# Rework of the dt projection (packed split weights, evacuation before the phase boundary) and of the first out-projection's opening and prelude schedule

A Trainium2 kernel in raw Bass, reviewed for correctness before it was run.

## The reference

~~~python
import math
import jax, jax.numpy as jnp
from jax import lax
import numpy as np
D_MODEL = 1024
BATCH = 1
SEQ = 1024
DEPTH = 1
DEC_BATCH = 8
DEC_SEQ = 4
PAST_LEN = 8192
PAGE_SIZE = 128
D_RG = D_MODEL
RG_BLOCKS = 8
RG_BLOCK_W = D_RG // RG_BLOCKS
RG_C = 8.0
CONV_W = 4
D_SSD = D_MODEL
SSD_HEAD_DIM = 64
SSD_HEADS = D_SSD // SSD_HEAD_DIM
SSD_GROUPS = 2
SSD_STATE = 128
SSD_CHUNK = 128
D_SSD_CONV = D_SSD + 2 * SSD_GROUPS * SSD_STATE
D_XA = D_MODEL
MEM_HEADS = 4
MEM_HEAD_DIM = D_XA // MEM_HEADS
N_MEM = 256
D_MIX = D_RG + D_SSD + D_XA
IN_SIZES = (D_RG, D_RG, D_SSD_CONV, D_SSD, SSD_HEADS, D_XA, D_XA)
D_IN = sum(IN_SIZES)
DEEPNORM_ALPHA = (2 * DEPTH) ** 0.25
DEEPNORM_BETA = (8 * DEPTH) ** -0.25
LN_EPS = 1e-5
RMS_EPS = 1e-5
kernel_name = 'hymba_style_rglru_ssd_memxattn_step'
def _causal_conv(u, buf, w, b):
    seqlen = u.shape[1]
    up = jnp.concatenate([buf.astype(jnp.float32), u], axis=1)
    w = w.astype(jnp.float32)
    y = up[:, 0:seqlen] * w[0]
    for k in range(1, CONV_W):
        y = y + up[:, k:k + seqlen] * w[k]
    return y + b.astype(jnp.float32), up[:, -(CONV_W - 1):]
def _rg_lru(u, h0, w_a, b_a, w_i, b_i, lam):
    bsz, seqlen, _ = u.shape
    f32 = jnp.float32
    ub = u.reshape(bsz, seqlen, RG_BLOCKS, RG_BLOCK_W)
    r = jax.nn.sigmoid(jnp.einsum('blki,kij->blkj', ub, w_a.astype(f32)).reshape(bsz, seqlen, D_RG) + b_a.astype(f32))
    i = jax.nn.sigmoid(jnp.einsum('blki,kij->blkj', ub, w_i.astype(f32)).reshape(bsz, seqlen, D_RG) + b_i.astype(f32))
    log_a = -RG_C * r * jax.nn.softplus(-lam.astype(f32))
    a = jnp.exp(log_a)
    bterm = jnp.sqrt(-jnp.expm1(2.0 * log_a)) * (i * u)
    bterm = bterm.at[:, 0].add(a[:, 0] * h0.astype(f32))
    def combine(left, right):
        a1, b1 = left
        a2, b2 = right
        return a1 * a2, a2 * b1 + b2
    _, h = lax.associative_scan(combine, (a, bterm), axis=1)
    return h, h[:, -1]
def _ssd_chunked(x, dt, a, bmat, cmat, h0):
    bsz, seqlen = x.shape[:2]
    q = SSD_CHUNK if seqlen % SSD_CHUNK == 0 else seqlen
    c = seqlen // q
    hg = SSD_HEADS // SSD_GROUPS
    xs = (x * dt[..., None]).reshape(bsz, c, q, SSD_GROUPS, hg, SSD_HEAD_DIM)
    da = (dt * a).reshape(bsz, c, q, SSD_GROUPS, hg)
    bc = bmat.reshape(bsz, c, q, SSD_GROUPS, SSD_STATE)
    cc = cmat.reshape(bsz, c, q, SSD_GROUPS, SSD_STATE)
    acum = jnp.cumsum(da, axis=2)
    causal = jnp.tril(jnp.ones((q, q), dtype=bool))
    seg = acum[:, :, :, None] - acum[:, :, None, :]
    decay = jnp.exp(jnp.where(causal[None, None, :, :, None, None], seg, -jnp.inf))
    cb = jnp.einsum('bcign,bcjgn->bcijg', cc, bc)
    y_diag = jnp.einsum('bcijg,bcijgh,bcjghp->bcighp', cb, decay, xs)
    decay_to_end = jnp.exp(acum[:, :, -1:] - acum)
    chunk_states = jnp.einsum('bcjgn,bcjgh,bcjghp->bcghpn', bc, decay_to_end, xs)
    chunk_decay = jnp.exp(acum[:, :, -1])
    def step(h, inp):
        st, dec = inp
        return h * dec[..., None, None] + st, h
    h0g = h0.reshape(bsz, SSD_GROUPS, hg, SSD_HEAD_DIM, SSD_STATE)
    h_last, h_in = lax.scan(step, h0g, (jnp.moveaxis(chunk_states, 1, 0), jnp.moveaxis(chunk_decay, 1, 0)))
    h_in = jnp.moveaxis(h_in, 0, 1)
    y_off = jnp.einsum('bcign,bcghpn,bcigh->bcighp', cc, h_in, jnp.exp(acum))
    y = (y_diag + y_off).reshape(bsz, seqlen, SSD_HEADS, SSD_HEAD_DIM)
    return y, h_last.reshape(bsz, SSD_HEADS, SSD_HEAD_DIM, SSD_STATE)
def _layer(x, mem_k, mem_v, rg_buf, rg_h0, ssd_buf, ssd_h0, wl):
    (w_in, rg_conv_w, rg_conv_b, w_rg_a, b_rg_a, w_rg_i, b_rg_i, rg_lambda,
     ssd_conv_w, ssd_conv_b, ssd_dt_bias, ssd_a_log, ssd_d, ssd_norm_g,
     w_out, ln_g, ln_b) = wl
    f32 = jnp.float32
    bsz, seqlen, _ = x.shape
    xf = x.astype(f32)
    proj = xf @ w_in.astype(f32)
    offs = np.cumsum(IN_SIZES)[:-1].tolist()
    rg_x, rg_gate, ssd_xbc, ssd_z, ssd_dt, xa_q, xa_gate = jnp.split(proj, offs, axis=-1)
    rg_u, rg_buf_new = _causal_conv(rg_x, rg_buf, rg_conv_w, rg_conv_b)
    rg_h, rg_h_last = _rg_lru(rg_u, rg_h0, w_rg_a, b_rg_a, w_rg_i, b_rg_i, rg_lambda)
    rg_out = rg_h * jax.nn.silu(rg_gate)
    xbc, ssd_buf_new = _causal_conv(ssd_xbc, ssd_buf, ssd_conv_w, ssd_conv_b)
    xbc = jax.nn.silu(xbc)
    gn = SSD_GROUPS * SSD_STATE
    s_x = xbc[..., :D_SSD].reshape(bsz, seqlen, SSD_HEADS, SSD_HEAD_DIM)
    s_b = xbc[..., D_SSD:D_SSD + gn].reshape(bsz, seqlen, SSD_GROUPS, SSD_STATE)
    s_c = xbc[..., D_SSD + gn:].reshape(bsz, seqlen, SSD_GROUPS, SSD_STATE)
    dt = jax.nn.softplus(ssd_dt + ssd_dt_bias.astype(f32))
    a = -jnp.exp(ssd_a_log.astype(f32))
    s_y, ssd_h_last = _ssd_chunked(s_x, dt, a, s_b, s_c, ssd_h0.astype(f32))
    s_y = s_y + ssd_d.astype(f32)[:, None] * s_x
    s_y = s_y.reshape(bsz, seqlen, D_SSD) * jax.nn.silu(ssd_z)
    s_y = s_y.reshape(bsz, seqlen, SSD_GROUPS, D_SSD // SSD_GROUPS)
    s_y = s_y * lax.rsqrt(jnp.mean(s_y * s_y, axis=-1, keepdims=True) + RMS_EPS)
    ssd_out = s_y.reshape(bsz, seqlen, D_SSD) * ssd_norm_g.astype(f32)
    q = xa_q.reshape(bsz, seqlen, MEM_HEADS, MEM_HEAD_DIM)
    s = jnp.einsum('blhd,bmhd->bhlm', q, mem_k.astype(f32)) * (MEM_HEAD_DIM ** -0.5)
    pr = jax.nn.softmax(s, axis=-1)
    o = jnp.einsum('bhlm,bmhd->blhd', pr, mem_v.astype(f32)).reshape(bsz, seqlen, D_XA)
    xa_out = o * jax.nn.silu(xa_gate)
    mix = jnp.concatenate([rg_out, ssd_out, xa_out], axis=-1) @ w_out.astype(f32)
    res = DEEPNORM_ALPHA * xf + mix
    mu = jnp.mean(res, axis=-1, keepdims=True)
    var = jnp.mean(jnp.square(res - mu), axis=-1, keepdims=True)
    y = (res - mu) * lax.rsqrt(var + LN_EPS) * ln_g.astype(f32) + ln_b.astype(f32)
    od = x.dtype
    return y.astype(od), rg_buf_new.astype(od), rg_h_last.astype(od), ssd_buf_new.astype(od), ssd_h_last.astype(od)
def setup_inputs(seed: int = 0) -> dict:
    key = jax.random.key(seed)
    ks = jax.random.split(key, 32)
    f32 = jnp.float32
    def nrm(k, shape, scale=1.0):
        return jax.random.normal(k, shape, f32) * scale
    x_prompt = nrm(ks[0], (BATCH, SEQ, D_MODEL))
    x_sample = nrm(ks[1], (DEC_BATCH, DEC_SEQ, D_MODEL))
    mem_prompt = nrm(ks[2], (BATCH, N_MEM, D_MODEL))
    state_rg_conv = nrm(ks[3], (DEPTH, DEC_BATCH, CONV_W - 1, D_RG))
    state_rg_h = nrm(ks[4], (DEPTH, DEC_BATCH, D_RG), 0.5)
    state_ssd_conv = nrm(ks[5], (DEPTH, DEC_BATCH, CONV_W - 1, D_SSD_CONV))
    state_ssd_h = nrm(ks[6], (DEPTH, DEC_BATCH, SSD_HEADS, SSD_HEAD_DIM, SSD_STATE), 0.1)
    cache_mem_k = nrm(ks[7], (DEPTH, DEC_BATCH, N_MEM, MEM_HEADS, MEM_HEAD_DIM))
    cache_mem_v = nrm(ks[8], (DEPTH, DEC_BATCH, N_MEM, MEM_HEADS, MEM_HEAD_DIM), DEEPNORM_BETA)
    w_in = nrm(ks[9], (DEPTH, D_MODEL, D_IN), D_MODEL ** -0.5)
    rg_conv_w = nrm(ks[10], (DEPTH, CONV_W, D_RG), CONV_W ** -0.5)
    rg_conv_b = nrm(ks[11], (DEPTH, D_RG), 0.01)
    w_rg_a = nrm(ks[12], (DEPTH, RG_BLOCKS, RG_BLOCK_W, RG_BLOCK_W), RG_BLOCK_W ** -0.5)
    b_rg_a = nrm(ks[13], (DEPTH, D_RG), 0.01)
    w_rg_i = nrm(ks[14], (DEPTH, RG_BLOCKS, RG_BLOCK_W, RG_BLOCK_W), RG_BLOCK_W ** -0.5)
    b_rg_i = nrm(ks[15], (DEPTH, D_RG), 0.01)
    a0 = jax.random.uniform(ks[16], (DEPTH, D_RG), f32, 0.9, 0.999)
    rg_lambda = jnp.log(a0) - jnp.log1p(-a0)
    ssd_conv_w = nrm(ks[17], (DEPTH, CONV_W, D_SSD_CONV), CONV_W ** -0.5)
    ssd_conv_b = nrm(ks[18], (DEPTH, D_SSD_CONV), 0.01)
    dt0 = jnp.exp(jax.random.uniform(ks[19], (DEPTH, SSD_HEADS), f32, math.log(1e-3), math.log(1e-1)))
    ssd_dt_bias = dt0 + jnp.log(-jnp.expm1(-dt0))
    ssd_a_log = jnp.log(jax.random.uniform(ks[20], (DEPTH, SSD_HEADS), f32, 1.0, 16.0))
    ssd_d = 1.0 + nrm(ks[21], (DEPTH, SSD_HEADS), 0.1)
    ssd_norm_g = 1.0 + nrm(ks[22], (DEPTH, D_SSD), 0.1)
    w_mem_k = nrm(ks[23], (DEPTH, D_MODEL, D_XA), D_MODEL ** -0.5)
    w_mem_v = nrm(ks[24], (DEPTH, D_MODEL, D_XA), D_MODEL ** -0.5 * DEEPNORM_BETA)
    w_out = nrm(ks[25], (DEPTH, D_MIX, D_MODEL), D_MIX ** -0.5 * DEEPNORM_BETA)
    ln_g = 1.0 + nrm(ks[26], (DEPTH, D_MODEL), 0.1)
    ln_b = nrm(ks[27], (DEPTH, D_MODEL), 0.01)
    return {
        'x_prompt': x_prompt, 'x_sample': x_sample, 'mem_prompt': mem_prompt,
        'state_rg_conv': state_rg_conv, 'state_rg_h': state_rg_h,
        'state_ssd_conv': state_ssd_conv, 'state_ssd_h': state_ssd_h,
        'cache_mem_k': cache_mem_k, 'cache_mem_v': cache_mem_v,
        'w_in': w_in, 'rg_conv_w': rg_conv_w, 'rg_conv_b': rg_conv_b,
        'w_rg_a': w_rg_a, 'b_rg_a': b_rg_a, 'w_rg_i': w_rg_i, 'b_rg_i': b_rg_i,
        'rg_lambda': rg_lambda, 'ssd_conv_w': ssd_conv_w, 'ssd_conv_b': ssd_conv_b,
        'ssd_dt_bias': ssd_dt_bias, 'ssd_a_log': ssd_a_log, 'ssd_d': ssd_d,
        'ssd_norm_g': ssd_norm_g, 'w_mem_k': w_mem_k, 'w_mem_v': w_mem_v,
        'w_out': w_out, 'ln_g': ln_g, 'ln_b': ln_b,
    }
def reference(x_prompt, x_sample, mem_prompt, state_rg_conv, state_rg_h, state_ssd_conv,
              state_ssd_h, cache_mem_k, cache_mem_v, w_in, rg_conv_w, rg_conv_b, w_rg_a,
              b_rg_a, w_rg_i, b_rg_i, rg_lambda, ssd_conv_w, ssd_conv_b, ssd_dt_bias,
              ssd_a_log, ssd_d, ssd_norm_g, w_mem_k, w_mem_v, w_out, ln_g, ln_b):
    f32 = jnp.float32
    bp = x_prompt.shape[0]
    yp, ys = x_prompt, x_sample
    rgc_p, rgh_p, sc_p, sh_p, mk_p, mv_p = [], [], [], [], [], []
    rgc_s, rgh_s, sc_s, sh_s = [], [], [], []
    memf = mem_prompt.astype(f32)
    for l in range(DEPTH):
        wl = (w_in[l], rg_conv_w[l], rg_conv_b[l], w_rg_a[l], b_rg_a[l], w_rg_i[l], b_rg_i[l],
              rg_lambda[l], ssd_conv_w[l], ssd_conv_b[l], ssd_dt_bias[l], ssd_a_log[l], ssd_d[l],
              ssd_norm_g[l], w_out[l], ln_g[l], ln_b[l])
        mk = (memf @ w_mem_k[l].astype(f32)).reshape(bp, N_MEM, MEM_HEADS, MEM_HEAD_DIM)
        mv = (memf @ w_mem_v[l].astype(f32)).reshape(bp, N_MEM, MEM_HEADS, MEM_HEAD_DIM)
        yp, a1, a2, a3, a4 = _layer(
            yp, mk, mv,
            jnp.zeros((bp, CONV_W - 1, D_RG), f32), jnp.zeros((bp, D_RG), f32),
            jnp.zeros((bp, CONV_W - 1, D_SSD_CONV), f32),
            jnp.zeros((bp, SSD_HEADS, SSD_HEAD_DIM, SSD_STATE), f32), wl)
        rgc_p.append(a1); rgh_p.append(a2); sc_p.append(a3); sh_p.append(a4)
        mk_p.append(mk.astype(x_prompt.dtype)); mv_p.append(mv.astype(x_prompt.dtype))
        ys, b1, b2, b3, b4 = _layer(
            ys, cache_mem_k[l], cache_mem_v[l], state_rg_conv[l], state_rg_h[l],
            state_ssd_conv[l], state_ssd_h[l], wl)
        rgc_s.append(b1); rgh_s.append(b2); sc_s.append(b3); sh_s.append(b4)
    return (yp, ys,
            jnp.stack(rgc_p), jnp.stack(rgh_p), jnp.stack(sc_p), jnp.stack(sh_p),
            jnp.stack(mk_p), jnp.stack(mv_p),
            jnp.stack(rgc_s), jnp.stack(rgh_s), jnp.stack(sc_s), jnp.stack(sh_s))
_drawn_inputs = setup_inputs
def setup_inputs(seed=0):
    import zlib
    import numpy as np
    out = dict(_drawn_inputs(seed))
    spreads = {}
    factors = {'cache_mem_k': 7.162,
     'cache_mem_v': 5.625,
     'b_rg_a': 8.0,
     'b_rg_i': 8.0,
     'ssd_conv_b': 3.335,
     'ssd_d': 3.547,
     'ln_b': 6.262}
    for name, (base, spread) in spreads.items():
        noise = np.random.default_rng([zlib.crc32(name.encode()), seed]).standard_normal(out[name].shape)
        drawn = base * np.exp(spread * noise) if base else spread * noise
        out[name] = __import__('jax').numpy.asarray(drawn.astype(out[name].dtype))
    for name, factor in factors.items():
        out[name] = (out[name] * factor).astype(out[name].dtype)
    return out
~~~

## The kernel before

This version passed the check below.

Parts that the change does not touch are left out, as marked.

~~~python
from contextlib import ExitStack
import concourse.bass as bass
from concourse import mybir
import numpy as np
F32 = mybir.dt.float32
F32R = mybir.dt.float32r
ALU = mybir.AluOpType
ACT = mybir.ActivationFunctionType
AX = mybir.AxisListType
P = 128
D = 1024
NT = D // P
SEQ, NB, DS = 1024, 8, 4
ST = NB * DS
T = SEQ + ST
CW = T // 3
LP = SEQ - 2 * CW
K1 = 3
PADW = K1 + SEQ + NB * (K1 + DS)
CV = PADW - K1
XBC = 12
NG, HG, HD, NS = 2, 8, 64, 128
NH = NG * HG
Q = 128
NC = SEQ // Q
MH, MD, NM = 4, 256, 256
NTT = (T + P - 1) // P
ALPHA = 2.0 ** 0.25
EPS = 1e-5
UNIT = 1024
RAW, SLOTS = 3, 3
D_BCAST, D_TURN = 10, 13
STEPS = 2 * NC + NG
HALVES = 2 * NC
AHEAD = SLOTS - 1
PARTS = 4
U_RG = 0
U_ORG = U_RG + 2 * NT
U_XBC = U_ORG + 8
U_Z = U_XBC + XBC
U_OSSD = U_Z + 3 * NT
U_Q = U_OSSD + 8
U_XG = U_Q + NT
U_OXA = U_XG + NT
UNITS = U_OXA + 8
J_RG = 0
J_DT = J_RG + 2 * NT
J_XBC = J_DT + 1
J_Z = J_XBC + XBC
J_Q = J_Z + NT
J_XG = J_Q + NT
LN_COLS = ((0, 400), (400, 400), (800, 256))
LN_W = LN_COLS[0][1]
LN_PIECES = (2, 2, 4)
LN_LAST = len(LN_COLS) - 1
def mix_tile(s, k):
    return (NT - 1 - k, (k + 4) % NT, k)[s]
IN_SHAPES = dict(
# ... lines 59 to 65 left out
OUT_SHAPES = dict(
# ... lines 67 to 69 left out
class Steps:
    def __init__(self, eng, sem):
        self.eng, self.sem, self.n = eng, sem, 0
    def did(self, ins):
        ins.then_inc(self.sem, 1)
        self.n += 1
    def settle(self):
        self.eng.wait_ge(self.sem, self.n)
def sample(ap):
# ... lines 79 to 81 left out
def hybrid_step(nc, A, O):
    with ExitStack() as top:
        def sem(name):
            return top.enter_context(nc.semaphore(name))
        def sb(stack, name, shape, dt=F32):
            return stack.enter_context(nc.sbuf_tensor(name, shape, dt))
# ... lines 88 to 99 left out
            ml = sb(c, "ml", [P, NT, T], F32R)
        mix = sb(top, "mix", [P, NT, T])
        wraw = sb(top, "wraw", [P, RAW, UNIT])
        with ExitStack() as c:
            w_room = sb(c, "w_room", [P, SLOTS, UNIT])
        whi = sb(top, "whi", [P, SLOTS, UNIT], F32R)
        wlo = sb(top, "wlo", [P, SLOTS, UNIT], F32R)
        ident = sb(top, "ident", [P, P])
        identr = sb(top, "identr", [P, P], F32R)
        bank = top.enter_context(nc.psum_tensor("bank", [P, 8, 512], F32))
        scratch = nc.dram_tensor("partial", [P, NT, T], F32, kind="Internal").ap()
        acum_rows = nc.dram_tensor("acum_rows", [2, NH, SEQ], F32, kind="Internal").ap()
        s_cp = sb(top, "s_cp", [P, NT, 2])
        z_0s = sb(top, "z_0s", [P, ST])
        z_0 = w_room[:, U_Z % SLOTS, :]
        ones = sb(top, "ones", [P, P])
        eps = sb(top, "eps", [P, 1])
        cg = top.enter_context(ExitStack())
        s_acs = sb(cg, "s_acs", [P, T], F32R)
        s_tok = sb(cg, "s_tok", [P, NTT, 48])
        s_dec = sb(cg, "s_dec", [P, 16, NH])
        s_sel = sb(cg, "s_sel", [P, NH, HD], F32R)
        s_nsel = sb(cg, "s_nsel", [P, NH], F32R)
        s_bat = sb(cg, "s_bat", [3 * ST, NB])
        s_maskr = sb(cg, "s_maskr", [P, P], F32R)
        s_smaskr = sb(cg, "s_smaskr", [ST, ST], F32R)
        c_par = sb(cg, "c_par", [P, XBC, 5])
        c_state = sb(cg, "c_state", [P, XBC, NB * K1])
        d_hp = sb(cg, "d_hp", [NH, 4])
        r_edge = sb(cg, "r_edge", [P, NT, 27])
        r_last = sb(cg, "r_last", [P, NT, 9])
        with ExitStack() as c:
            d_w = sb(c, "d_w", [P, NT * NH])
            d_wh = sb(c, "d_wh", [P, NT * NH], F32R)
            d_wl = sb(c, "d_wl", [P, NT * NH], F32R)
            r_par = sb(c, "r_par", [P, NT, 8])
            r_der = sb(c, "r_der", [P, 3, NT])
            r_tmp = sb(c, "r_tmp", [P, 4, NT])
            r_state = sb(c, "r_state", [P, NT, NB * K1])
            r_h0 = sb(c, "r_h0", [P, NT, NB])
            r_w = sb(c, "r_w", [P, 2, 2 * P])
            r_xpad = sb(c, "r_xpad", [P, PADW + 1])
            r_u = sb(c, "r_u", [P, PADW + 1])
            r_th = sb(c, "r_th", [P, PADW + 1])
            r_v = sb(c, "r_v", [P, PADW + 1])
            r_a = sb(c, "r_a", [P, PADW + 1])
            r_t = sb(c, "r_t", [P, PADW + 1])
            r_g = sb(c, "r_g", [P, T])
        with ExitStack() as c:
            d_ts = sb(c, "d_ts", [48, T])
            d_da = sb(c, "d_da", [NH, T])
            d_acum = sb(c, "d_acum", [NH, T])
            d_keep = sb(c, "d_keep", [NH, Q + ST])
# ... lines 153 to 336 left out
        def step_decays(e):
            L = k_L[:, e % 2]
# ... lines 339 to 444 left out
        def _(pool):
# ... lines 446 to 513 left out
            for k in range(NT):
                lo_units(U_Z + 3 * k + 1 if k else U_Z + AHEAD, U_Z + 3 * k + (2 if k else 4))
                if k % 4 and k < NT - 1:
                    pool.wait_ge(z_sqd, k + 1)
                    if k % 4 > 1:
                        pool.wait_ge(z_ssd, k - 1 - k // 4)
                    nc.gpsimd.tensor_tensor(z_ss[:, k // 4, :], z_ss[:, k // 4, :], z_sq[:], ALU.add).then_inc(z_ssd, 1)
                if k:
                    lo_units(U_Z + 3 * k + 2, U_Z + 3 * k + 4)
            lo_units(U_OSSD + 1, UNITS)
            for i, (c0, w) in enumerate(LN_COLS):
                for ob in range(1, NT - (i == LN_LAST)):
# ... lines 526 to 528 left out
                    gtt(o_acc[:, i, 0:w], o_acc[:, i, 0:w] if ob > 1 else o_res[:, 0, c0:c0 + w], o_res[:, ob, c0:c0 + w],
                        ALU.add).then_inc(ln_acc, 1)
        @block.tensor
        def _(pe):
            mm = nc.tensor.matmul
            def split_product(out, lh, ll, rh, rl, first, last):
                mm(out, lh, rh, start=first, stop=False)
                mm(out, lh, rl, start=False, stop=False)
                return mm(out, ll, rh, start=False, stop=last)
            def project(j, wh, wl, m, bank_free, beside=lambda i: None):
                def product(c, k):
                    cols = slice(CW * c, CW * c + CW)
# ... lines 541 to 543 left out
                if j == J_RG:
                    for k in range(NT):
                        pe.wait_ge(x_lo, k + 1)
                        for c in range(3):
                            last = product(c, k)
                            if k == NT - 1:
                                last.then_inc(proj_ready, 1)
                    return
                for c in range(3):
                    bank_free(c)
                    for k in range(NT):
                        last = product(c, k)
                        if k < NT - 1:
                            beside(c * NT + k)
                    last.then_inc(proj_ready, 1)
                    beside(c * NT + NT - 1)
            def project_unit(j, n, bank_free, beside=lambda i: None):
                pe.wait_ge(*split_ready(n))
                project(j, whi[:, n % SLOTS, :], wlo[:, n % SLOTS, :], P, bank_free, beside)
            def project_all(j, n, tiles, freed, before, phase, first_free):
                for k in range(tiles):
# ... lines 565 to 571 left out
                    project_unit(j + k, n + k, bank_free)
            def out_project(s, base, wide, first_free, after_step=lambda n: None):
                def product(ob, c, k):
                    cols, w, u = slice(CW * c, CW * c + CW), slice(k * P, (k + 1) * P), (base + ob) % SLOTS
# ... lines 576 to 601 left out
            def out_normalised(turn_samples):
# ... lines 603 to 620 left out
                def sums(i):
                    w = LN_COLS[i][1]
                    pe.wait_ge(ln_acc, (NT - 1) * i + NT - 1)
                    mm(bank[:, 6, 0:w], ones[:], o_acc[:, i, 0:w], start=True, stop=True).then_inc(ln_mean, 1)
                def squares(i):
                    w = LN_COLS[i][1]
                    pe.wait_ge(ln_sq, i + 1)
                    mm(bank[:, 7, 0:w], ones[:], o_sq[:, 0, 0:w], start=True, stop=True).then_inc(ln_var, 1)
                for ks in (range(NT // 2), range(NT // 2, NT)):
                    for obs in ((0, 1), (2,)):
# ... lines 631 to 646 left out
                pe.wait_ge(out_added, 6 * NT + NT * len(LN_COLS))
                mm(bank[:, 6, 0:w], ones[:], o_res[:, NT - 1, c0:c0 + w], start=False, stop=True).then_inc(ln_mean, 1)
                for n, obs in ln_pieces(LN_LAST):
                    pe.wait_ge(ln_sqd, n + 1)
# ... lines 651 to 653 left out
            for i in range(NT):
                def x_bank_free(c):
                    if i:
                        pe.wait_ge(proj_evac, 3 * (i - 1) + c + 1)
                def g_bank_free(c):
                    if i:
                        pe.wait_ge(gate_used, 3 * (i - 1) + c + 1)
                project_unit(J_RG + 2 * i, U_RG + 2 * i, x_bank_free)
                project_unit(J_RG + 2 * i + 1, U_RG + 2 * i + 1, g_bank_free)
                pe.wait_ge(rg_conv, i + 1)
                pe.wait_ge(rw_in[i % 2], 16 * (i // 2 + 1))
                for c in range(3):
                    cols = slice(K1 + c * (CV // 3), K1 + (c + 1) * (CV // 3))
                    for w in range(2):
                        if 3 * i + c:
                            pe.wait_ge(rg_tanh, 2 * (3 * i + c) - 1 + w)
                        mm(bank[:, 6 + w, 0:CV // 3], r_w[:, i % 2, w * P:(w + 1) * P], r_u[:, cols],
                           start=True, stop=True).then_inc(rg_gates, 1)
            pe.wait_ge(d_lo, 1)
            pe.wait_ge(proj_evac, 3 * NT)
            project(J_DT, d_wh, d_wl, NH, lambda c: None)
            leave_phase(pe)
            def ssd_prelude(n):
                if n == D_BCAST:
                    pe.wait_ge(d_diag, 1)
                    mm(bank[:, 7, 0:16 * NH], d_ones, d_lw[:, 0:16 * NH],
                       start=True, stop=True).then_inc(d_bcast, 1)
                if n == D_TURN:
                    pe.wait_ge(d_decay, 1)
                    pe.wait_ge(d_free, 1)
                    for k in range(NTT):
                        m = min(P, T - k * P)
                        last = nc.tensor.transpose(bank[0:m, 7, k * 48:(k + 1) * 48], d_ts[:, k * P:k * P + m],
                                                   ident[0:48, 0:48])
                    last.then_inc(d_turned, 1)
            def after_recurrence(ob, c):
                pe.wait_ge(*((proj_evac, 3 * NT + c + 1) if ob else (gate_used, 3 * (NT - 1) + c + 1)))
            out_project(0, U_ORG, 1, after_recurrence, ssd_prelude)
            leave_phase(pe)
            project_all(J_XBC, U_XBC, XBC, proj_evac, 3 * (NT + 1), "O0", lambda b: bank_added(0, b))
            leave_phase(pe)
            project_unit(J_Z, U_Z, lambda c: pe.wait_ge(proj_evac, 3 * (NT + 1) + 3 * (XBC - 2) + c + 1))
            def before_scan(e):
                q, tt = step_shape(e)
                g = e % 2
                tk = slice(tt * P, tt * P + q)
                mask = s_maskr if e >= 2 else s_smaskr
                if e == 0:
                    pe.wait_ge(proj_evac, 3 * (NT + 1 + XBC))
                    pe.wait_ge(c_out, XBC - 1)
                else:
                    pe.wait_ge(k_m, e)
                if e >= 3:
                    pe.wait_ge(k_btc, e - 2)
                if e == 1:
                    pe.wait_ge(z0_evac, 3)
# ... lines 710 to 721 left out
                nc.tensor.transpose(bank[0:q, 1, 0:P], bc[:, g, tk], ident[:])
                mm(bank[0:q, 1, P:P + q], bc[:, g, tk], bc[:, 2 + g, tk], start=True, stop=True).then_inc(k_turned, 1)
                if e:
                    pe.wait_ge(k_exp, e)
# ... lines 726 to 750 left out
                if e >= 2:
                    pe.wait_ge(e_b, e - 1)
                    if e >= 3:
                        pe.wait_ge(*((k_hd, e - 3) if e >= 4 else (e_hd, 1)))
                    mm(bank[:, 6, :], e_bm[:, e % 2, :], e_xd3[:, g, :], start=True, stop=True).then_inc(e_st, 1)
            def finish_step(e):
                q, tt = step_shape(e)
# ... lines 758 to 805 left out
            def square_sums(g, thirds=range(3)):
                pe.wait_ge(const_set, 1)
                pe.wait_ge(gate_used, 3 * NT + (12 if g == 0 else 21))
                for c in thirds:
# ... lines 810 to 864 left out
            def scores(u):
                heads, bk, _, _ = pair(u)
                t = u // 2
                pe.wait_ge(*((a_e, u - 1) if u >= 2 else (proj_evac, 3 * (NT + 1 + XBC + NT - 1 + u))))
                for j in range(2):
                    h = heads.start + j
# ... lines 871 to 929 left out
        def _(act):
# ... lines 931 to 933 left out
            def hi_units(upto):
                for n in range(his[0], min(upto, UNITS)):
                    act.wait_ge(unit_landed[n % RAW], 16 * (n // RAW + 1))
                    if n >= SLOTS:
                        act.wait_ge(*((proj_ready, 3 * (J_XG + NT)) if n >= U_OXA + SLOTS else unit_used(n - SLOTS)))
                    fn(hi_of(n), wraw[:, n % RAW, :], ACT.Copy).then_inc(hi_done, 1)
                his[0] = max(his[0], min(upto, UNITS))
            def evac(j, c, dst):
                act.wait_ge(proj_ready, 3 * j + c + 1)
                fn(dst[:, CW * c:CW * c + CW], bank[:, 3 * (j % 2) + c, 0:CW], ACT.Copy).then_inc(proj_evac, 1)
            def evac_padded(j, c, dst):
                act.wait_ge(proj_ready, 3 * j + c + 1)
                src = bank[:, 3 * (j % 2) + c, 0:CW]
                if c < 2:
                    fn(dst[:, K1 + CW * c:K1 + CW * c + CW], src, ACT.Copy).then_inc(proj_evac, 1)
                else:
                    fn(dst[:, K1 + CW * c:K1 + SEQ], src[:, 0:LP], ACT.Copy)
                    fn(padded_samples(dst)[:, :, K1:], src[:, LP:CW].rearrange("p (b i) -> p b i", i=DS),
                       ACT.Copy).then_inc(proj_evac, 1)
            def gate_thirds(j, dst):
                for c in range(3):
                    act.wait_ge(proj_ready, 3 * j + c + 1)
                    fn(dst[:, CW * c:CW * c + CW], bank[:, 3 * (j % 2) + c, 0:CW], ACT.Tanh, scale=0.5).then_inc(gate_tanh, 1)
            def softplus_exp(turn, e):
                act.wait_ge(sp_dve, 2 * turn + 1)
# ... lines 959 to 964 left out
            def load_part(n):
# ... lines 966 to 971 left out
                act.dma_start(o_part[s][:, n % PARTS, :], (scratch if s else A["xT"])[:, ob, cols]).then_inc(
                    part_in[n % PARTS], 16)
            def out_steps(s, base, limit, after_step=lambda q: None):
                n0 = 3 * NT * s
                for q in range(3 * NT):
                    cols, ob = third(q)
                    act.wait_ge(out_added, n0 + q + 1)
                    act.dma_start(scratch[:, ob, cols], o_part[s][:, (n0 + q) % PARTS, :]).then_inc(
                        part_out[(n0 + q) % PARTS], 16)
                    if 1 <= q and q + PARTS - 1 < 3 * NT:
                        load_part(n0 + q + PARTS - 1)
                    if q % 3 == 2:
                        hi_units(min(base + ob + SLOTS + 1, limit))
                    after_step(q)
                wait_for_stores(act, s)
            for k in range(NT):
                act.wait_ge(x_in[k], 16)
                fn(xh[:, k, :], mix[:, k, :], ACT.Copy).then_inc(x_hi, 1)
                if k == 0:
                    hi_units(1)
            hi_units(3)
            act.wait_ge(dw_in, 96)
            fn(d_wh[:], d_w[:], ACT.Copy).then_inc(d_hi, 1)
            softplus_exp(0, r_tmp[:, 1, :])
            softplus_log(0, r_tmp[:, 2, :], r_tmp[:, 3, :])
            act.wait_ge(ident_in, 16)
            fn(identr[:], ident[:], ACT.Copy).then_inc(ident_r, 1)
            act.wait_ge(rpar_ready, 1)
            for i in range(NT):
                if i:
                    act.wait_ge(gate_mixed, i)
                for c in range(3):
                    evac_padded(J_RG + 2 * i, c, r_xpad)
                hi_units(2 * i + SLOTS + 1)
                if 1 <= i <= 4:
                    mix_hi_part(0, i - 1)
                gate_thirds(J_RG + 2 * i + 1, r_g)
                for c in range(3):
                    cols = slice(K1 + c * (CV // 3), K1 + (c + 1) * (CV // 3))
                    for w, dst in ((0, r_th), (1, r_v)):
                        act.wait_ge(rg_gates, 6 * i + 2 * c + w + 1)
                        fn(dst[:, cols], bank[:, 6 + w, 0:CV // 3], ACT.Tanh, scale=0.5,
                           bias=r_der[:, 1 + w, i:i + 1]).then_inc(rg_tanh, 1)
                hi_units(min(2 * i + SLOTS + 2, U_ORG + AHEAD))
                act.wait_ge(rg_tanh, 6 * i + 6)
                cols = slice(K1, K1 + CV)
                cp = r_der[:, 0, i:i + 1]
                own.did(fn(r_a[:, cols], r_th[:, cols], ACT.Exp, scale=cp, bias=cp))
                fn(r_t[:, cols], r_th[:, cols], ACT.Tanh, scale=cp, bias=cp).then_inc(rg_decay, 1)
                own.settle()
                act.wait_ge(rg_conv, i + 1)
                fn(r_xpad[:, cols], r_a[:, cols], ACT.Square).then_inc(rg_decay, 1)
                act.wait_ge(rg_s, i + 1)
                fn(r_xpad[:, cols], r_t[:, cols], ACT.Sqrt, scale=-0.25).then_inc(rg_root, 1)
            end_phase(act, "R")
            def ssd_prelude(q):
                if q == -1:
                    act.wait_ge(d_zero, 1)
                    act.wait_ge(dw_in, 96)
                    for c in range(3):
                        act.wait_ge(proj_ready, 3 * J_DT + c + 1)
                        fn(d_ts[0:NH, CW * c:CW * c + CW], bank[0:NH, 3 * (J_DT % 2) + c, 0:CW], ACT.Identity,
                           bias=d_hp[:, 0:1]).then_inc(proj_evac, 1)
                if q == 0:
                    act.wait_ge(d_in, 80)
                    own.did(fn(s_maskr[:], d_c1[:], ACT.Copy))
                    own.did(fn(s_smaskr[:], d_c2[:], ACT.Copy))
                    own.did(fn(s_sel[:], d_c3[:].unsqueeze(2).to_broadcast([P, NH, HD]), ACT.Copy))
                    own.did(fn(s_nsel[:], d_c3[:], ACT.Copy, scale=-1.0))
                    own.did(fn(d_hp[:, 2:3], d_hp[:, 1:2], ACT.Exp))
                if q == 1:
                    softplus_exp(1, d_da[:])
                if q == 2:
                    softplus_log(1, d_acum[:], d_lw[:])
                if q == 7:
                    act.wait_ge(d_acum_ready, NC + 1)
                    act.wait_ge(const_set, 3)
                    own.did(fn(s_acs[64:96, 0:SEQ].rearrange("p (c i) -> p c i", i=Q),
                               d_c4[64:96, :].unsqueeze(2).to_broadcast([32, NC, Q]), ACT.Copy))
                    fn(s_acs[0:NH, :], d_acum[:], ACT.Copy).then_inc(d_hi, 1)
                    act.wait_ge(d_last, 1)
                    fn(d_el[:], d_al[:], ACT.Exp).then_inc(d_exp, 1)
                if q == 8:
                    act.wait_ge(d_rows, 1)
                    fn(d_ts[32:48, :], d_da[:], ACT.Exp).then_inc(d_decay, 1)
            for n in range(PARTS):
                load_part(n)
# ... lines 1059 to 1086 left out
            for e in range(STEPS):
                q, _ = step_shape(e)
                g = e % 2
                if e == 0:
                    act.wait_ge(proj_ready, 3 * J_Z + 3)
                    for c in range(3):
                        src = bank[:, 3 * (J_Z % 2) + c, 0:CW]
# ... lines 1094 to 1128 left out
            act.wait_ge(stored, 64)
            act.wait_ge(const_set, 2)
            def deviations(g, thirds=range(3)):
                for c in thirds:
                    act.wait_ge(z_sum, 3 * g + c + 1)
                    fn(z_ss[:, g, CW * c:CW * c + CW], bank[:, 3 * ((J_Z + 5 + 3 * g) % 2) + c, 0:CW], ACT.Sqrt,
                       scale=1.0 / (4 * P), bias=eps[:, 0:1]).then_inc(z_std, 1)
            def scaled_hi(k):
                act.wait_ge(z_g, k + 1)
                mix_hi_part(1, k)
            for k in range(NT):
# ... lines 1140 to 1145 left out
                if k == NT - 1:
                    act.wait_ge(z_ssd, 5)
                    for c in range(3):
                        cols = slice(CW * c, CW * c + CW)
                        act.wait_ge(proj_ready, 3 * (J_Z + k) + c + 1)
                        fn(z_t[:, cols], bank[:, 3 * ((J_Z + k) % 2) + c, 0:CW], ACT.Tanh, scale=0.5).then_inc(gate_tanh, 1)
                        act.wait_ge(*((z_gated, c + 1) if c < 2 else (gate_mixed, 2 * NT)))
                        fn(z_sq[:, cols], mix[:, k, cols], ACT.Square).then_inc(z_sqd, 1)
                    hi_units(U_Z + 3 * k + 2)
                else:
                    if k:
                        gate_thirds(J_Z + k, z_t)
                    else:
                        fn(z_t[:, 0:SEQ], z_0, ACT.Tanh, scale=0.5).then_inc(gate_tanh, 1)
                        fn(z_t[:, SEQ:T], z_0s[:], ACT.Tanh, scale=0.5).then_inc(gate_tanh, 2)
                        hi_units(U_Z + 3)
                        act.wait_ge(gate_used, 3 * NT + 3)
# ... lines 1163 to 1225 left out
            act.wait_ge(b_m, 1)
            fn(b_p[:], bank[:, 6, 0:NM], ACT.Exp, scale=MD ** -0.5, bias=b_mx[:, 0:1], accum_out=b_sm[:, 0:1]).then_inc(b_e, 1)
            for k in range(NT):
                if k:
# ... lines 1230 to 1248 left out
            for i, (c0, w) in enumerate(LN_COLS):
# ... lines 1250 to 1254 left out
                act.wait_ge(ln_var, i + 1)
                fn(o_dev[:, 0:w], bank[:, 7, 0:w], ACT.Sqrt, scale=1.0 / D, bias=eps[:, 0:1]).then_inc(ln_std, 1)
                act.wait_ge(ln_in, 16)
                for n, obs in ln_pieces(i):
# ... lines 1259 to 1264 left out
        def _(dve):
# ... lines 1266 to 1270 left out
            def softplus_add(turn, e, w):
                dve.wait_ge(sp_act, 2 * turn + 1)
                ts_(w, e, 1.0, None, ALU.add).then_inc(sp_dve, 1)
            def softplus_end(turn, z, e, w, lw, out):
                dve.wait_ge(sp_act, 2 * turn + 2)
# ... lines 1276 to 1292 left out
            def fill_history(dst, state):
                own.did(copy(padded_samples(dst)[:, :, 0:K1], state.rearrange("p (b j) -> p b j", j=K1)))
            def gate_thirds(j, n, buf, kept=None):
                for c in range(3):
                    dve.wait_ge(gate_tanh, 3 * n + c + 1)
# ... lines 1298 to 1304 left out
            def lo_unit(n):
                dve.wait_ge(hi_done, n + 1)
                tt_(wlo[:, n % SLOTS, :], wraw[:, n % RAW, :], whi[:, n % SLOTS, :].bitcast(F32),
                    ALU.subtract).then_inc(lo_dve, 1)
            def mix_lo_part(s, k, cols=slice(0, T)):
                dve.wait_ge(mix_hi, NT * s + k + 1)
                tt_(ml[:, k, cols], mix[:, k, cols], o_mh[s][:, mix_tile(s, k), cols].bitcast(F32),
                    ALU.subtract).then_inc(mix_lo, 1)
            def out_steps(s, after_step=lambda q: None):
                n0 = 3 * NT * s
                for q in range(3 * NT):
                    n = n0 + q
                    dve.wait_ge(out_ready, n + 1)
                    dve.wait_ge(part_in[n % PARTS], 16 * (n // PARTS + 1))
                    part = o_part[s][:, n % PARTS, :]
                    stt(part, part, 1.0 if s else ALPHA, bank[:, 3 * ((q // 3 + 1) % 2) + q % 3, 0:CW], ALU.mult,
                        ALU.add).then_inc(out_added, 1)
                    after_step(q)
            for k in range(NT):
                dve.wait_ge(x_hi, k + 1)
                tt_(xl[:, k, :], mix[:, k, :], xh[:, k, :].bitcast(F32), ALU.subtract).then_inc(x_lo, 1)
                if k in (0, NT - 1):
                    lo_unit(k // (NT - 1))
            dve.wait_ge(d_hi, 1)
            tt_(d_wl[:], d_w[:], d_wh[:].bitcast(F32), ALU.subtract).then_inc(d_lo, 1)
            dve.wait_ge(rpar_in, 48)
            own.did(ts_(r_tmp[:, 0, :], r_par[:, :, 7], -1.0, None, ALU.mult))
            own.did(ts_(r_der[:, 1, :], r_par[:, :, 5], 0.5, None, ALU.mult))
            own.did(ts_(r_der[:, 2, :], r_par[:, :, 6], 0.5, None, ALU.mult))
            own.did(nc.vector.memset(r_xpad[:, 0:K1], 0.0))
            own.settle()
            z, e, w, lw = (r_tmp[:, i, :] for i in range(4))
            softplus_begin(z, e)
            softplus_add(0, e, w)
            softplus_end(0, z, e, w, lw, r_der[:, 0, :])
            ts_(r_der[:, 0, :], r_der[:, 0, :], -4.0, None, ALU.mult).then_inc(rpar_ready, 1)
            for i in range(NT):
                fill_history(r_xpad, r_state[:, i, :])
                own.settle()
                dve.wait_ge(proj_evac, 3 * i + 3)
                edges(r_edge[:, i, :], r_xpad)
                convolve(r_xpad, r_u, lambda k: r_par[:, i, k:k + 1], r_par[:, i, 4:5], rg_conv)
                if 1 <= i <= 4:
# ... lines 1348 to 1353 left out
                dve.wait_ge(rg_decay, 2 * i + 2)
                stt(r_t[:, cols], r_xpad[:, cols], 1.0, r_t[:, cols], ALU.add, ALU.mult).then_inc(rg_s, 1)
                dve.wait_ge(rg_root, i + 1)
                own.settle()
                own.did(tt_(r_v[:, cols], r_v[:, cols], r_xpad[:, cols], ALU.mult))
                own.did(nc.vector.memset(padded_samples(r_a)[:, :, K1 - 1:K1], 0.0))
                own.settle()
                own.did(copy(padded_samples(r_v)[:, :, K1 - 1:K1], r_h0[:, i, :].unsqueeze(2)))
                own.settle()
                own.did(nc.vector.tensor_tensor_scan(r_th[:, cols], r_a[:, cols], r_v[:, cols], 0.0, ALU.mult, ALU.add))
                own.settle()
                copy(r_last[:, i, 0:1], r_th[:, K1 + SEQ - 1:K1 + SEQ])
                copy(r_last[:, i, 1:9].unsqueeze(2), padded_samples(r_th)[:, :, K1 + DS - 1:K1 + DS])
                stt(mix[:, i, 0:SEQ], r_th[:, K1:K1 + SEQ], 0.5, r_g[:, 0:SEQ], ALU.mult, ALU.mult)
                stt(sample(mix[:, i, :]), padded_samples(r_th)[:, :, K1:], 0.5, sample(r_g), ALU.mult,
                    ALU.mult).then_inc(gate_mixed, 1)
            end_phase(dve, "R")
            def ssd_prelude(q):
                r = "p (c i) -> p c i"
                if q == 0:
                    dve.wait_ge(proj_evac, 3 * NT + 3)
                    softplus_begin(d_ts[0:NH, :], d_da[:])
                elif q == 1:
                    softplus_add(1, d_da[:], d_acum[:])
                elif q == 3:
                    softplus_end(1, d_ts[0:NH, :], d_da[:], d_acum[:], d_lw[:], d_ts[0:NH, :])
                elif q == 4:
                    own.did(nc.vector.memset(d_ones, 1.0))
                    own.did(ts_(d_da[:], d_ts[0:NH, :], d_hp[:, 2:3], -1.0, ALU.mult, ALU.mult))
                    own.settle()
                elif q == 6:
                    dve.wait_ge(d_in, 80)
                    for k in range(NTT):
                        m = min(P, T - k * P)
                        keep = d_keep[:, 0:Q] if k < NC else d_keep[:, Q:Q + ST]
                        nc.vector.tensor_tensor_scan(d_acum[:, k * P:k * P + m], keep, d_da[:, k * P:k * P + m], 0.0,
                                                     ALU.mult, ALU.add).then_inc(d_acum_ready, 1)
                    dve.wait_ge(d_acum_ready, NTT)
                    own.did(copy(d_al[:, 0:NC], d_acum[:, 0:SEQ].rearrange(r, i=Q)[:, :, Q - 1]))
                    own.settle()
                    copy(d_al[:, NC:16], sample(d_acum)[:, :, DS - 1]).then_inc(d_last, 1)
                elif q == 7:
                    dve.wait_ge(d_last, 1)
                    for cols, al, i in ((slice(0, SEQ), d_al[:, 0:NC], Q), (slice(SEQ, T), d_al[:, NC:16], DS)):
                        last = tt_(d_da[:, cols].rearrange(r, i=i), al.unsqueeze(2).to_broadcast([NH, 8, i]),
                                   d_acum[:, cols].rearrange(r, i=i), ALU.subtract)
                        if i == Q:
                            own.did(last)
                    last.then_inc(d_rows, 1)
                    dve.wait_ge(d_hi, 2)
                    dve.wait_ge(const_set, 3)
                    tt_(s_acs[32:48, :], d_acum[:], s_acs[0:NH, :].bitcast(F32), ALU.subtract).then_inc(d_low, 1)
                    dve.wait_ge(d_exp, 1)
                    dve.wait_ge(ident_in, 16)
                    tt_(d_dg, ident[0:NH, 0:NH].unsqueeze(1).to_broadcast([NH, 16, NH]),
                        d_el[:].unsqueeze(2).to_broadcast([NH, 16, NH]), ALU.mult).then_inc(d_diag, 1)
                elif q == D_BCAST + 2:
                    dve.wait_ge(d_bcast, 1)
                    copy(s_dec[:].rearrange("p a b -> p (a b)"), bank[:, 7, 0:16 * NH]).then_inc(d_free, 1)
                elif q == D_TURN + 1:
                    dve.wait_ge(d_turned, 1)
                    own.did(copy(s_tok[:, 0:NC, :].rearrange("p a b -> p (a b)"), bank[:, 7, 0:NC * 48]))
                    own.did(copy(s_tok[0:ST, NC, :], bank[0:ST, 7, NC * 48:NTT * 48]))
            for k in range(4, NT):
                mix_lo_part(0, k)
            out_steps(0, ssd_prelude)
            end_phase(dve, "O0")
            dve.wait_ge(dw_in, 96)
            own.did(ts_(c_par[:].rearrange("p a b -> p (a b)"), c_par[:].rearrange("p a b -> p (a b)"), 0.5, None, ALU.mult))
            own.did(nc.vector.memset(c_xpad[:, 0:K1], 0.0))
            def finish_xbc(k, i=0):
# ... lines 1425 to 1434 left out
            for k in range(XBC):
# ... lines 1436 to 1442 left out
                for i, part in enumerate(parts):
                    dve.wait_ge(proj_evac, 3 * (NT + 1 + k) + (3 if part.stop == CV else 2))
                    if part.stop == CV:
                        last = edges(c_edge[:, k, :], c_xpad)
# ... lines 1447 to 1454 left out
            def decays(e):
# ... lines 1456 to 1475 left out
                if e >= 2:
                    dve.wait_ge(e_st, e - 1)
                    dve.wait_ge(e_hm, e - 1)
                    h = e_h[:, b % 2, 512 * g:512 * g + 512]
                    tt_(h, h, bank[:, 6, :], ALU.add).then_inc(e_hd, 1)
                dve.wait_ge(k_exp, e + 1)
                L = step_decays(e)
                tt_(L, L, bank[0:q, 1, P:P + q].unsqueeze(1).to_broadcast([q, HG, q]), ALU.mult).then_inc(k_m, 1)
            def finish_step(e):
                q, tt = step_shape(e)
# ... lines 1486 to 1488 left out
                if e >= 2:
                    dve.wait_ge(k_ea, e + 1)
                    own.did(tt_(k_EA[:, g], k_EA[:, g], bank[:, 4, :].rearrange("p (t i) -> p t i", t=4), ALU.mult))
                    own.settle()
                    tt_(k_EA[:, g], k_EA[:, g], within, ALU.add).then_inc(k_yd, 1)
                for t in range(4 if e < 2 else 0):
                    x = mix[:, 4 * g + t, tt * P:tt * P + q]
# ... lines 1496 to 1500 left out
                if e >= 2:
                    dve.wait_ge(k_st, e - 1)
                    dve.wait_ge(k_hm, e - 1)
                    h = k_h[:, 512 * g:512 * g + 512]
                    tt_(h, h, bank[:, 6, :], ALU.add).then_inc(k_hd, 1)
            def split_sample_step(e):
                dve.wait_ge(e_hi, e + 1)
                own.did(tt_(e_bt3[2 * ST:3 * ST, e, :], e_bt[:, e, :], e_bt3[0:ST, e, :].bitcast(F32), ALU.subtract))
                tt_(e_xd3[ST:2 * ST, e, :], e_xd[:, e].rearrange("p h d -> p (h d)"), e_xd3[0:ST, e, :].bitcast(F32),
                    ALU.subtract).then_inc(e_lo, 1)
            for e in range(STEPS):
                decays(e)
# ... lines 1513 to 1526 left out
            def add_last_squares(c):
                cols = slice(CW * c, CW * c + CW)
                dve.wait_ge(z_sqd, NT + c)
                tt_(z_ss[:, 1, cols], z_ss[:, 1, cols], z_sq[:, cols], ALU.add).then_inc(z_last, 1)
            def last_gate():
                k = NT - 1
# ... lines 1533 to 1548 left out
            for k in range(NT):
                if k == 0:
                    dve.wait_ge(stored, 64)
                    for h in (0, 4):
                        dve.wait_ge(m_hid, h // 4 + 1)
                        tt_(m_l[:, h:h + 4, :], m_raw[:, h:h + 4, :], m_h[:, h:h + 4, :].bitcast(F32),
                            ALU.subtract).then_inc(m_lod, 1)
                if k == NT - 1:
                    last_gate()
# ... lines 1558 to 1560 left out
                else:
                    dve.wait_ge(gate_tanh, 3 * NT + 1)
                    stt(z_t[:, 0:SEQ], z_t[:, 0:SEQ], 1.0, z_0, ALU.add, ALU.mult).then_inc(gate_used, 1)
                    dve.wait_ge(gate_tanh, 3 * NT + 3)
                    stt(z_t[:, SEQ:T], z_t[:, SEQ:T], 1.0, z_0s[:], ALU.add, ALU.mult).then_inc(gate_used, 2)
# ... lines 1566 to 1684 left out
OFFSETS = dict(rg_x=0, rg_gate=D, xbc=2 * D, z=2 * D + XBC * P, dt=3 * D + XBC * P, q=3 * D + XBC * P + NH)
# ... lines 1686 to 1689 left out
def lay_out(i):
# ... lines 1691 to 1719 left out
    return dict(
# ... lines 1721 to 1737 left out
        c_chunk=np.concatenate([np.zeros((64, NC), f), np.tile(np.eye(NC, dtype=f), (4, 1)), np.zeros((32, NC), f)]),
        c_batch=np.tile(np.arange(ST)[:, None] // DS == np.arange(NB)[None, :], (3, 1)).astype(f),
    )
def kernel(**inputs):
# ... lines 1742 to 1745 left out
    A = {k: nc.dram_tensor(f"in_{k}", s, F32, kind="ExternalInput").ap() for k, s in IN_SHAPES.items()}
    O = {k: nc.dram_tensor(f"out_{k}", s, F32, kind="ExternalOutput").ap() for k, s in OUT_SHAPES.items()}
# ... lines 1748 to 1763 left out
~~~

## The change

The dt projection uses only 16 of the stationary columns, so the high and low weight parts are packed side by side in one 48-column operand, with a zero band between them. Two products per tile then replace three. The raw result is evacuated into `d_raw` before the R phase ends, in the space of `s_acs`, which is not needed yet; the two parts are added on the vector engine in the prelude. With the dt banks freed earlier, the first out-projection can open two output blocks at once, and its two prelude steps on the tensor engine move three steps later.

~~~diff
--- before.py
+++ after.py
@@ -28,9 +28,9 @@
 ALPHA = 2.0 ** 0.25
 EPS = 1e-5
 UNIT = 1024
 RAW, SLOTS = 3, 3
-D_BCAST, D_TURN = 10, 13
+D_BCAST, D_TURN = 13, 16
 STEPS = 2 * NC + NG
 HALVES = 2 * NC
 AHEAD = SLOTS - 1
 PARTS = 4
@@ -114,8 +114,10 @@
         z_0 = w_room[:, U_Z % SLOTS, :]
         ones = sb(top, "ones", [P, P])
         eps = sb(top, "eps", [P, 1])
         cg = top.enter_context(ExitStack())
+        with ExitStack() as c:
+            d_raw = sb(c, "d_raw", [P, T])
         s_acs = sb(cg, "s_acs", [P, T], F32R)
         s_tok = sb(cg, "s_tok", [P, NTT, 48])
         s_dec = sb(cg, "s_dec", [P, 16, NH])
         s_sel = sb(cg, "s_sel", [P, NH, HD], F32R)
@@ -129,10 +131,9 @@
         r_edge = sb(cg, "r_edge", [P, NT, 27])
         r_last = sb(cg, "r_last", [P, NT, 9])
         with ExitStack() as c:
             d_w = sb(c, "d_w", [P, NT * NH])
-            d_wh = sb(c, "d_wh", [P, NT * NH], F32R)
-            d_wl = sb(c, "d_wl", [P, NT * NH], F32R)
+            d_ws = sb(c, "d_ws", [P, NT, 48], F32R)
             r_par = sb(c, "r_par", [P, NT, 8])
             r_der = sb(c, "r_der", [P, 3, NT])
             r_tmp = sb(c, "r_tmp", [P, 4, NT])
             r_state = sb(c, "r_state", [P, NT, NB * K1])
@@ -670,9 +671,14 @@
                         mm(bank[:, 6 + w, 0:CV // 3], r_w[:, i % 2, w * P:(w + 1) * P], r_u[:, cols],
                            start=True, stop=True).then_inc(rg_gates, 1)
             pe.wait_ge(d_lo, 1)
             pe.wait_ge(proj_evac, 3 * NT)
-            project(J_DT, d_wh, d_wl, NH, lambda c: None)
+            for c in range(3):
+                for k in range(NT):
+                    for x in (xh, xl):
+                        last = mm(bank[0:48, 3 * (J_DT % 2) + c, 0:CW], d_ws[:, k, :], x[:, k, CW * c:CW * c + CW],
+                                  start=k == 0 and x is xh, stop=k == NT - 1 and x is xl)
+                last.then_inc(proj_ready, 1)
             leave_phase(pe)
             def ssd_prelude(n):
                 if n == D_BCAST:
                     pe.wait_ge(d_diag, 1)
@@ -687,9 +693,9 @@
                                                    ident[0:48, 0:48])
                     last.then_inc(d_turned, 1)
             def after_recurrence(ob, c):
                 pe.wait_ge(*((proj_evac, 3 * NT + c + 1) if ob else (gate_used, 3 * (NT - 1) + c + 1)))
-            out_project(0, U_ORG, 1, after_recurrence, ssd_prelude)
+            out_project(0, U_ORG, 2, after_recurrence, ssd_prelude)
             leave_phase(pe)
             project_all(J_XBC, U_XBC, XBC, proj_evac, 3 * (NT + 1), "O0", lambda b: bank_added(0, b))
             leave_phase(pe)
             project_unit(J_Z, U_Z, lambda c: pe.wait_ge(proj_evac, 3 * (NT + 1) + 3 * (XBC - 2) + c + 1))
@@ -990,9 +996,11 @@
                 if k == 0:
                     hi_units(1)
             hi_units(3)
             act.wait_ge(dw_in, 96)
-            fn(d_wh[:], d_w[:], ACT.Copy).then_inc(d_hi, 1)
+            dw = d_w[:].rearrange("p (k h) -> p k h", h=NH)
+            own.did(fn(d_ws[:, :, NH:2 * NH], dw, ACT.Copy, scale=0.0))
+            fn(d_ws[:, :, 0:NH], dw, ACT.Copy).then_inc(d_hi, 1)
             softplus_exp(0, r_tmp[:, 1, :])
             softplus_log(0, r_tmp[:, 2, :], r_tmp[:, 3, :])
             act.wait_ge(ident_in, 16)
             fn(identr[:], ident[:], ACT.Copy).then_inc(ident_r, 1)
@@ -1022,17 +1030,19 @@
                 act.wait_ge(rg_conv, i + 1)
                 fn(r_xpad[:, cols], r_a[:, cols], ACT.Square).then_inc(rg_decay, 1)
                 act.wait_ge(rg_s, i + 1)
                 fn(r_xpad[:, cols], r_t[:, cols], ACT.Sqrt, scale=-0.25).then_inc(rg_root, 1)
+            act.wait_ge(dw_in, 96)
+            act.wait_ge(const_set, 3)
+            for c in range(3):
+                act.wait_ge(proj_ready, 3 * J_DT + c + 1)
+                fn(d_raw[0:48, CW * c:CW * c + CW], bank[0:48, 3 * (J_DT % 2) + c, 0:CW], ACT.Copy).then_inc(proj_evac, 1)
             end_phase(act, "R")
             def ssd_prelude(q):
                 if q == -1:
                     act.wait_ge(d_zero, 1)
-                    act.wait_ge(dw_in, 96)
-                    for c in range(3):
-                        act.wait_ge(proj_ready, 3 * J_DT + c + 1)
-                        fn(d_ts[0:NH, CW * c:CW * c + CW], bank[0:NH, 3 * (J_DT % 2) + c, 0:CW], ACT.Identity,
-                           bias=d_hp[:, 0:1]).then_inc(proj_evac, 1)
+                    own.did(fn(d_ts[0:NH, :], d_raw[0:NH, :], ACT.Identity, bias=d_hp[:, 0:1]))
+                    fn(d_lw[:], d_raw[32:48, :], ACT.Copy).then_inc(d_exp, 1)
                 if q == 0:
                     act.wait_ge(d_in, 80)
                     own.did(fn(s_maskr[:], d_c1[:], ACT.Copy))
                     own.did(fn(s_smaskr[:], d_c2[:], ACT.Copy))
@@ -1325,9 +1335,10 @@
                 tt_(xl[:, k, :], mix[:, k, :], xh[:, k, :].bitcast(F32), ALU.subtract).then_inc(x_lo, 1)
                 if k in (0, NT - 1):
                     lo_unit(k // (NT - 1))
             dve.wait_ge(d_hi, 1)
-            tt_(d_wl[:], d_w[:], d_wh[:].bitcast(F32), ALU.subtract).then_inc(d_lo, 1)
+            tt_(d_ws[:, :, 2 * NH:3 * NH], d_w[:].rearrange("p (k h) -> p k h", h=NH), d_ws[:, :, 0:NH].bitcast(F32),
+                ALU.subtract).then_inc(d_lo, 1)
             dve.wait_ge(rpar_in, 48)
             own.did(ts_(r_tmp[:, 0, :], r_par[:, :, 7], -1.0, None, ALU.mult))
             own.did(ts_(r_der[:, 1, :], r_par[:, :, 5], 0.5, None, ALU.mult))
             own.did(ts_(r_der[:, 2, :], r_par[:, :, 6], 0.5, None, ALU.mult))
@@ -1370,9 +1381,11 @@
             end_phase(dve, "R")
             def ssd_prelude(q):
                 r = "p (c i) -> p c i"
                 if q == 0:
-                    dve.wait_ge(proj_evac, 3 * NT + 3)
+                    dve.wait_ge(d_exp, 1)
+                    own.did(tt_(d_ts[0:NH, :], d_ts[0:NH, :], d_lw[:], ALU.add))
+                    own.settle()
                     softplus_begin(d_ts[0:NH, :], d_da[:])
                 elif q == 1:
                     softplus_add(1, d_da[:], d_acum[:])
                 elif q == 3:
@@ -1402,9 +1415,9 @@
                     last.then_inc(d_rows, 1)
                     dve.wait_ge(d_hi, 2)
                     dve.wait_ge(const_set, 3)
                     tt_(s_acs[32:48, :], d_acum[:], s_acs[0:NH, :].bitcast(F32), ALU.subtract).then_inc(d_low, 1)
-                    dve.wait_ge(d_exp, 1)
+                    dve.wait_ge(d_exp, 2)
                     dve.wait_ge(ident_in, 16)
                     tt_(d_dg, ident[0:NH, 0:NH].unsqueeze(1).to_broadcast([NH, 16, NH]),
                         d_el[:].unsqueeze(2).to_broadcast([NH, 16, NH]), ALU.mult).then_inc(d_diag, 1)
                 elif q == D_BCAST + 2:
~~~

## The check

The check is the build for the chip, then a run in the instruction-level simulator with its race detector on. The run must end, and the outputs must be finite and agree with the reference within bounds. The ways it can end:

A. it passes
B. a data race: two accesses to the same memory (SBUF, PSUM or DRAM) that nothing orders, a PSUM bank conflict among them
C. a semaphore race: a wait that different increments can meet, or an increment or clear that is not ordered with a wait and can change what the wait sees
D. deadlock or hang: instructions wait on each other for ever, whether the build finds the cycle, the simulator stops, or the run times out
E. NaN or inf turns up in an output or on the way
F. wrong values: finite, but they differ from the reference by more than the check allows
G. a read of memory that was never written or still holds another tile's data, or an access out of bounds
H. the build refuses the kernel: no space, an operand or instruction that the hardware rules do not allow, or a check of the builder such as low-precision accumulation
I. the chip stops the program with an error

## The review, before the run

**Packed product.** `d_ws[:, k, :]` holds high parts in columns 0–15, zeros in 16–31 and low parts in 32–47. Rows 0–15 of the result are wh·(xh+xl) and rows 32–47 are wl·(xh+xl). Their sum is the old three-term product plus wl·xl, which only helps. Each bank has one start (`k == 0 and x is xh`) and one stop. The output is 352 columns, within a bank.

**Weights ready.** ACT writes the zero band, then the high part with `d_hi`. DVE waits for `d_hi`, writes the low part and raises `d_lo`, on which PE waits. The zero band has only `own.did`, but the next ACT instruction's completion covers it. `evac_padded` already relies on this: its first copy carries no increment.

**Banks 0–2.** J_DT is 16, so the product uses banks 0–2, last read by the evacuation of unit 14 (`proj_evac` 24 = 3·NT, awaited). `proj_ready` goes 48→51 and `proj_evac` 24→27, as before. Out block 1 waits for 3·NT+c+1, now reached inside phase R.

**`d_raw` over `s_acs`.** Both are [P, T] at four bytes, opened at the same stack position, so they coincide.
- Clear against first write: ACT now waits `const_set, 3` before writing `d_raw`.
- Rows 0–15 and 32–47 are later fully rewritten with `d_acum` and its residue.
- Rows 16–31 are not rewritten, but the zero weights leave them exactly zero. Rows 48 and up are untouched.
- DVE's write of `s_acs[32:48, :]` follows ACT's read of `d_raw[32:48, :]` through `d_exp` 1.

**Read-back of `d_raw` on ACT.** No explicit `proj_evac` wait precedes the reads at q == -1. `end_phase(act, "R")` and then `d_zero` lie between. The pool's clear of `d_ts` reuses R memory that ACT reads (`r_der`) and PE reads (the dt weights), so this chain already had to cover the end of ACT's R work. The helper body is not shown.

**`d_lw`, `d_ts`, `d_exp`.** ACT writes `d_ts[0:NH]`, then `d_lw` with `d_exp` 1. DVE waits for it, adds and settles, then starts softplus. ACT rewrites `d_lw` only at q == 2, behind `sp_dve`. The wait for `d_el` is correctly raised to 2. Both DVE inputs start at partition 0.

**Deadlock.** ACT now waits for the dt products before ending R. PE needs only `d_lo` and `proj_evac` 24 for them, so there is no cycle. The wait on `const_set` 3 would hang only if the pool cleared `s_acs` after R. The space belongs to `cg` and has no earlier tenant, so an early clear is natural, but that code is hidden.

**Two blocks wide.** Units 16 and 17 sit in slots 1 and 2. ACT converts both in R, since the limit `U_ORG + AHEAD` is 18, and their slots depend only on units 13 and 14. Blocks 0 and 1 use banks 3–5 and 0–2, each guarded by `after_recurrence`.

**Moved steps.** PE step 13 needs `d_diag` from DVE q == 7. DVE q == 15 needs `d_bcast` from PE 13. PE step 16 needs `d_free` from q == 15, which needs product 15, already issued. DVE q == 17 needs `d_turned` from PE 16. All lie below 24, and no two DVE branches coincide.

**Space.** `d_ws` takes 1536 bytes where 1024 were used, so the R scope grows by 512 bytes to about 35 KiB. By estimate the total with the R scope open stays well under the roughly 208 KiB that the Trainium skill's "SBUF — State Buffer" page gives as usable. `mix_hi_part(0, ...)` writes tiles 7 to 4 of `o_mh` during R, presumably above this scope. A likely layout leaves about 5 KB; if the real margin were under 512 bytes, `r_g` would collide with tile 4.

**Least trusted place.** The aliasing of `d_raw` with `s_acs`, because the place of the pool's clear and the phase helper are unseen; the 512-byte shift under `o_mh` comes next.

A 72%, B 11%, C 1%, D 7%, E 1%, F 3%, G 2%, H 3%, I 0%

Forecast: A.

## The result

The version read memory that it had not written, or went out of bounds.

~~~text
RuntimeError: Attempt to read data for sbuf tensor s_acs (id: 28) accessed memory that's potentially conflicting with
  - d_raw (line 87, 
~~~

## The repair

A later version passed the same check. Against the failing version:

~~~diff
--- before.py
+++ after.py
@@ -1029,19 +1029,20 @@
                 own.settle()
                 act.wait_ge(rg_conv, i + 1)
                 fn(r_xpad[:, cols], r_a[:, cols], ACT.Square).then_inc(rg_decay, 1)
                 act.wait_ge(rg_s, i + 1)
                 fn(r_xpad[:, cols], r_t[:, cols], ACT.Sqrt, scale=-0.25).then_inc(rg_root, 1)
             act.wait_ge(dw_in, 96)
             act.wait_ge(const_set, 3)
             for c in range(3):
                 act.wait_ge(proj_ready, 3 * J_DT + c + 1)
-                fn(d_raw[0:48, CW * c:CW * c + CW], bank[0:48, 3 * (J_DT % 2) + c, 0:CW], ACT.Copy).then_inc(proj_evac, 1)
+                fn(d_raw[0:NH, CW * c:CW * c + CW], bank[0:NH, 3 * (J_DT % 2) + c, 0:CW], ACT.Copy)
+                fn(d_raw[32:48, CW * c:CW * c + CW], bank[32:48, 3 * (J_DT % 2) + c, 0:CW], ACT.Copy).then_inc(proj_evac, 1)
             end_phase(act, "R")
             def ssd_prelude(q):
                 if q == -1:
                     act.wait_ge(d_zero, 1)
                     own.did(fn(d_ts[0:NH, :], d_raw[0:NH, :], ACT.Identity, bias=d_hp[:, 0:1]))
                     fn(d_lw[:], d_raw[32:48, :], ACT.Copy).then_inc(d_exp, 1)
                 if q == 0:
                     act.wait_ge(d_in, 80)
                     own.did(fn(s_maskr[:], d_c1[:], ACT.Copy))
~~~

## Why

**The fault.** `d_raw` is opened and closed at the top of `cg`, just before `s_acs`, and both are [P, T] at four bytes. They occupy the same bytes, as the tool message confirms by naming both. The evacuation of the dt product writes 48 rows under the name `d_raw`:

`fn(d_raw[0:48, CW * c:CW * c + CW], bank[0:48, 3 * (J_DT % 2) + c, 0:CW], ACT.Copy).then_inc(proj_evac, 1)`

Over the three trips of `c` this covers columns 0 to 1055, which is all of T, on partitions 0 to 47.

In the lines shown, three later writes go to this space under the name `s_acs`:

- `fn(s_acs[0:NH, :], d_acum[:], ACT.Copy)` covers rows 0–15.
- `tt_(s_acs[32:48, :], d_acum[:], ...)` covers rows 32–47.
- The copy into `s_acs[64:96, 0:SEQ]` covers rows that `d_raw` never wrote.

Rows 16–31 are the remainder. ACT waits for `const_set` 3 before the evacuation, so any earlier clear of `s_acs` that this count marks is already done. The evacuation then writes over rows 16–31, and nothing shown writes them again as `s_acs`. A later read of `s_acs` that spans those rows meets bytes whose last writer was `d_raw`. The simulator reports this as an access "potentially conflicting with" `d_raw`.

The values are not at fault. Columns 16–31 of `d_ws` are zero, so product rows 16–31 are zero, which is what a cleared `s_acs` would hold there. The check goes by which tensor owns the bytes, not by what they contain.

**The repair.** The single copy becomes two per trip, one for rows 0–15 and one for rows 32–47. Rows 16–31 are then never written through `d_raw`, so they keep the owner and content that `s_acs` gave them. The rows still written as `d_raw` are exactly those rewritten as `s_acs` later. This is a cure: by the lines shown, no byte of `s_acs` is left with `d_raw` as its last writer. The unneeded band was the only part of `d_raw` that `s_acs` did not write again.

The increment stays on the second copy, so `proj_evac` still rises by one per trip and the counts do not change. The unchanged wait on `const_set` 3 still keeps the clear from landing on top of `d_raw`.

The zero band in `d_ws` remains in the repaired version. The matmul still reads all 48 columns, so those columns must still be written, although nothing reads their product any more. The packed product, the two-block opening, the moved `D_BCAST` and `D_TURN`, and the 512 bytes added by `d_ws` are the same in both versions. They passed with the repair, so none of them is the fault by itself; the packed product only supplied the unneeded band that was copied.

**Not settled.** The reading instruction is not named and the message is cut off. The readers in the scan are in left-out lines. A matmul that contracts `s_acs` with `s_sel` over many partitions is the likely one, since `s_sel` spans all P rows. The clear itself is also in left-out lines; it is inferred from the waits on `const_set` 3.

## On a chip

Probably no harm: by the code, rows 16–31 would hold exact zeros from the zero weight columns, the same values a clear leaves, so only the checker's ownership rule objects. This rests on the code alone; no run on a chip is shown.

## The review in hindsight

The review found the exact rows and passed over them: "Rows 16–31 are not rewritten, but the zero weights leave them exactly zero." It judged the bytes by their value and assumed that equal values make the read legal. It did not ask under which name they were last written.

The code shown gave most of the answer. `d_raw[0:48, ...]` covers rows 0–47, while the later `s_acs` writes cover 0–15, 32–47 and 64–95. That leaves 16–31 owned by `d_raw`, and the review itself had established that the clear comes before that write. A simulator that tracks ownership refuses a matmul's read of `s_acs` over that band. The wide read is in left-out lines, but `s_sel` at [P, NH, HD] made one likely.

The review did name the aliasing of `d_raw` with `s_acs` as the least trusted place. Its stated worry was the unseen clear and phase helper, so its weight went to B and D, and G got 2%.

## What to carry to other kernels

When a temporary borrows the space of a tensor that was cleared earlier, list the rows the temporary writes and subtract the rows the tensor fully rewrites before its next read. Any remainder that a later read covers still belongs to the temporary, and the simulator can refuse it even if the bytes hold the right values. Write only the rows that are needed, rather than a span that includes padding between them.
